# A change to a kernel

A Trainium2 kernel in Tile. Each change is traced through the code before it is run; then its result is given, and at the end why.

## The inputs

From the reference program:

~~~python
D_MODEL = 1024
BATCH = 1
SEQ = 1024
DEPTH = 1
CTX_LEN = 256
GRID_W = 64
MLA_HEADS = 8
NOPE_DIM = 64
ROPE_DIM = 32
V_DIM = 64
QK_DIM = NOPE_DIM + ROPE_DIM
Q_LORA = 256
KV_LORA = 128
MLA_WIDTH = MLA_HEADS * V_DIM
F_GROUPS = 4
F_GROUP_DIM = 128
F_WIDTH = F_GROUPS * F_GROUP_DIM
D_MIX = MLA_WIDTH + F_WIDTH
IN_SPLITS = (Q_LORA, KV_LORA, ROPE_DIM, MLA_WIDTH, F_WIDTH, F_WIDTH)
D_IN = sum(IN_SPLITS)
ROPE_BASE = 10000.0
Q_BLOCK = 128
LN_EPS = 1e-6
DEEPNORM_ALPHA = (2.0 * DEPTH) ** 0.25
DEEPNORM_BETA = (8.0 * DEPTH) ** -0.25
kernel_name = "hybrid_mla_fnet_prefix_block"
_drawn_inputs = setup_inputs
def setup_inputs(seed: int = 0) -> dict:
    key = jax.random.key(seed)
    ks = jax.random.split(key, 20)
    f32 = jnp.float32
    nrm = lambda k, shape, s: jax.random.normal(k, shape, f32) * s
    return {
        "x": nrm(ks[0], (BATCH, SEQ, D_MODEL), 1.0),
        "c": nrm(ks[1], (BATCH, D_MODEL), 1.0),
        "ctx": nrm(ks[2], (BATCH, CTX_LEN, D_MODEL), 1.0),
        "c_ctx": nrm(ks[3], (D_MODEL,), 1.0),
        "w_ada": nrm(ks[4], (DEPTH, D_MODEL, 3 * D_MODEL), 0.5 * D_MODEL ** -0.5),
        "b_ada": nrm(ks[5], (DEPTH, 3 * D_MODEL), 0.02),
        "w_in": nrm(ks[6], (DEPTH, D_MODEL, D_IN), D_MODEL ** -0.5),
        "b_in": nrm(ks[7], (DEPTH, D_IN), 0.02),
        "q_norm_g": 1.0 + nrm(ks[8], (DEPTH, Q_LORA), 0.02),
        "w_q_up": nrm(ks[9], (DEPTH, Q_LORA, MLA_HEADS * QK_DIM), Q_LORA ** -0.5),
        "kv_norm_g": 1.0 + nrm(ks[10], (DEPTH, KV_LORA), 0.02),
        "w_kv_up": nrm(ks[11], (DEPTH, KV_LORA, MLA_HEADS * (NOPE_DIM + V_DIM)), KV_LORA ** -0.5),
        "w_fourier": nrm(ks[12], (DEPTH, F_WIDTH, F_WIDTH), F_WIDTH ** -0.5),
        "b_fourier": nrm(ks[13], (DEPTH, F_WIDTH), 0.02),
        "w_out": nrm(ks[14], (DEPTH, D_MIX, D_MODEL), DEEPNORM_BETA * D_MIX ** -0.5),
        "b_out": nrm(ks[15], (DEPTH, D_MODEL), 0.02),
        "post_ln_g": 1.0 + nrm(ks[16], (DEPTH, D_MODEL), 0.02),
        "post_ln_b": nrm(ks[17], (DEPTH, D_MODEL), 0.02),
    }
def setup_inputs(seed=0):
    import zlib
    import numpy as np
    out = dict(_drawn_inputs(seed))
    spreads = {}
    factors = {'ctx': 8.0,
     'c_ctx': 8.0,
     'b_ada': 8.0,
     'b_in': 8.0,
     'q_norm_g': 8.0,
     'w_q_up': 8.0,
     'kv_norm_g': 8.0,
     'w_kv_up': 3.114,
     'b_fourier': 64.0,
     'b_out': 22.193,
     'post_ln_g': 7.963,
     'post_ln_b': 8.226}
    for name, (base, spread) in spreads.items():
        noise = np.random.default_rng([zlib.crc32(name.encode()), seed]).standard_normal(out[name].shape)
        drawn = base * np.exp(spread * noise) if base else spread * noise
        out[name] = __import__('jax').numpy.asarray(drawn.astype(out[name].dtype))
    for name, factor in factors.items():
        out[name] = (out[name] * factor).astype(out[name].dtype)
    return out
~~~

## The kernel

This version passes the check below. Parts that the changes do not touch are left out, as marked.

~~~python
import math
from contextlib import ExitStack
import numpy as np
import concourse.bass as bass
import concourse.tile as tile
from concourse import mybir
from concourse.masks import make_identity
from concourse._compat import with_exitstack
F32 = mybir.dt.float32
F32R = mybir.dt.float32r
F16 = mybir.dt.float16
BF16 = mybir.dt.bfloat16
# ... lines 13 to 17 left out
PSUM = bass.MemoryType.PSUM
P = 128
D = 1024
T = 1024
TC = 256
HEADS = 8
QK = 96
# ... lines 25 to 33 left out
SEQ = "h0' s S0b f ga S0a P0 S1a P1 S1c S0c m0 l0' gv S1b c0 x1' h1' t0 Ra m1 Rv x0 c1 t1 l1' f ga gv".split()
PVL = eval('[[0,1,2,3,4],[5,6,7,8,9]]')
TABP = eval('(("to", 0),)')
HI_CUTS = (((0, 1280, 'a'),), ((0, 1280, 'a'),))
LO_CUTS = (((0, 1280, 'p'),), ((0, 1280, 'p'),))
RBE = 'p'
GME = 'p'
LAST = {30: "oe h0' S0b S0a P0 S1a P1 S1c S0c m0 l0' S1b c0 x1' T1a' T1b' t0 U1a' T1c' Ra m1 Rv x0 c1 t1 U1b' U1c'".split(),
        31: "x1' E T0a' T0b' P0 U0a' T0c' P1 U0b' U0c' Ra Rv s T1a' T1b' U1a' E T1c' U1b' U1c' s r".split(),
# ... lines 43 to 55 stand in the diff
STEPS = {18: (("w", 0, 0), ("m", 4), ("m", 5)), 21: (("w", 1, 0), ("m", 6), ("m", 7)), 29: (("w", 0, 1),)}
# ... lines 57 to 63 stand in the diff
BP = False
BQ = {"0": False, "1": True, "v": "v"}['0']
BV = False
BACC = {'dynamic_dma_scratch_size': int('1024')}
LIFT = 15.0 * math.log(2.0)
@with_exitstack
def tile_hybrid_block(ctx: ExitStack, tc: tile.TileContext, a, out, dbg=None):
    nc = tc.nc
    const = ctx.enter_context(tc.tile_pool(name="const", bufs=1))
    big = ctx.enter_context(tc.tile_pool(name="big", bufs=NU4))
    small = ctx.enter_context(tc.tile_pool(name="small", bufs=2))
    def u4(shape, dt, name):
        return big.tile(shape, dt, tag="u4", name=name)
# ... lines 77 to 87 stand in the diff
        rest.append((hi, lo, src))
    def lo_v():
        hi, lo, src = rest.pop()
        nc.vector.tensor_tensor(out=lo, in0=src, in1=hi.bitcast(F32), op=ALU.subtract)
    def value(hi):
        return hi.bitcast(F32) if hi.dtype == F32R else hi
    def split_ps(hi, lo, ps, scale=None):
        if scale is None:
            nc.scalar.activation(out=hi, in_=ps, func=AF.Copy)
            nc.vector.tensor_tensor(out=lo, in0=ps, in1=value(hi), op=ALU.subtract)
        else:
            nc.scalar.activation(out=hi, in_=ps, func=AF.Copy, scale=scale)
            nc.vector.scalar_tensor_tensor(out=lo, in0=ps, scalar=scale, in1=value(hi),
                                           op0=ALU.mult, op1=ALU.subtract)
    def rsqrt(y, v, n):
        hv = small.tile([P, n], F32, tag="rs_v", name="rs_v")
        t = small.tile([P, n], F32, tag="rs_t", name="rs_t")
        nc.scalar.activation(out=t, in_=v, func=AF.Sqrt, bias=eps)
        nc.vector.tensor_scalar(out=hv, in0=v, scalar1=EPS, scalar2=-0.5, op0=ALU.add, op1=ALU.mult)
        nc.vector.reciprocal(out=y, in_=t)
        if n == 1:
            nc.vector.scalar_tensor_tensor(out=t, in0=y, scalar=hv, in1=y, op0=ALU.mult, op1=ALU.mult)
        else:
            nc.vector.tensor_tensor(out=t, in0=y, in1=y, op=ALU.mult)
            nc.vector.tensor_tensor(out=t, in0=t, in1=hv, op=ALU.mult)
        nc.vector.scalar_tensor_tensor(out=y, in0=t, scalar=1.5, in1=y, op0=ALU.add, op1=ALU.mult)
    def ln_stats(mv, xt):
        st = small.tile([P, 2, 6], F32, tag="bn", name="bn")
        for i in range(2):
            nc.vector.bn_stats(out=st[:, i, :], in_=xt[:, i * 512:(i + 1) * 512])
        nc.vector.bn_aggr(out=mv, in_=st)
    def dump(name, ap):
        if dbg is not None and name in dbg:
            nc.sync.dma_start(out=dbg[name], in_=ap)
    def mm3(ps, pairs, start=True):
        n = len(pairs)
        for i, (sh, sl, mh, ml) in enumerate(pairs):
            nc.tensor.matmul(ps, lhsT=sh, rhs=mh, start=(start and i == 0), stop=False)
            nc.tensor.matmul(ps, lhsT=sh, rhs=ml, start=False, stop=False)
            nc.tensor.matmul(ps, lhsT=sl, rhs=mh, start=False, stop=(i == n - 1))
    cols = const.tile([P, 51], F32, name="cols")
    nc.sync.dma_start(out=cols, in_=a["cols"])
# ... lines 130 to 135 stand in the diff
    make_identity(nc, ident)
    sel4 = const.tile([P, 4], F32, name="sel4")
    nc.vector.tensor_tensor(out=sel4[:, 0:2], in0=ident[:, 0:2], in1=ident[:, 32:34], op=ALU.add)
    nc.vector.tensor_tensor(out=sel4[:, 2:4], in0=ident[:, 64:66], in1=ident[:, 96:98], op=ALU.add)
    tr_ctx, ps_ctx, start_ctx = ExitStack(), ExitStack(), ExitStack()
    pools["tr"] = tr_ctx.enter_context(tc.tile_pool(name="ps_tr", bufs=3, space=PSUM, reuse_waits="tile"))
    pools["mm"] = ps_ctx.enter_context(tc.tile_pool(name="ps_mm", bufs=5, space=PSUM, reuse_waits="tile"))
    init = start_ctx.enter_context(tc.tile_pool(name="init", bufs=int("18"), reuse_waits="tile"))
    sc32 = init.tile([P, 8, 32], F32, tag="sc32", name="sc32", bufs=1)
# ... lines 145 to 148 left out
    def mm(name):
        return pools["mm"].tile([P, 512], F32, tag="mm", name=name)
# ... lines 151 to 155 left out
    class WBlock:
# ... lines 157 to 161 left out
        def load_half(self, kh):
            raw = i4([P, 4, 256], f"wr{self.col}_{kh}") if self.late else u4([P, 4, 256], F32, f"wr{self.col}_{kh}")
            nc.sync.dma_start(out=raw, in_=w_in[:, 4 * kh:4 * kh + 4, self.col:self.col + 256])
            self.raw[kh] = raw
        def split(self, kh, act=False, k0=0, k1=4):
            if k0 == 0:
                self.parts = (u4([P, 4, 256], F32R, f"wh{self.col}_{kh}"),
                              u4([P, 4, 256], F32R, f"wl{self.col}_{kh}"))
            hi, lo = self.parts
            (split_ps if act else split)(hi[:, k0:k1], lo[:, k0:k1], self.raw[kh][:, k0:k1])
            for k in range(k0, k1):
                self.hi[4 * kh + k] = hi[:, k, :]
                self.lo[4 * kh + k] = lo[:, k, :]
    class WPack:
# ... lines 176 to 186 left out
        def split(self, kh, i, how=None, p0=0, p1=4):
            if p0 == 0:
                self.parts = (u4([P, 4, 256], F32R, f"wh{kh}{i}"), u4([P, 4, 256], F32R, f"wl{kh}{i}"))
            hi, lo = self.parts
            (how or split)(hi[:, p0:p1], lo[:, p0:p1], self.raw[kh, i][:, p0:p1])
            for p in range(p0, p1):
                k, b = divmod(4 * i + p, 3)
                self.blocks[b].hi[4 * kh + k] = hi[:, p, :]
                self.blocks[b].lo[4 * kh + k] = lo[:, p, :]
    mod = const.tile([P, 8, 4], F32, name="mod")
    w_mod = a["w_ada"].rearrange("(k p) (s c) -> p k s c", p=P, s=3)
    GROUPS = [(i,) for i in range(8)]
    ada, ada_ps, ada_rows = {}, {}, {}
    def load_group(g):
        n = P * len(GROUPS[g])
        kk = 512 // n
        c0 = P * GROUPS[g][0]
        for k0 in range(0, 8, kk):
            w = i4([P, kk, 2, n], f"wada{g}_{k0}")
            for j in range(2):
                nc.sync.dma_start(out=w[:, :, j], in_=w_mod[:, k0:k0 + kk, j, c0:c0 + n])
            for i in range(kk):
                ada[g, k0 + i] = w[:, i]
    def ada_mms(g):
        n = P * len(GROUPS[g])
        ps = ada_ps[g] = tr(f"ada{g}")
# ... lines 213 to 217 left out
        row = small.tile([P, 256], F32, tag="h", name="row", bufs=4)
        nc.scalar.activation(out=row[:, 0:n], in_=ps[:, 0:n], func=AF.Copy)
        ada_rows[g] = row
    def ada_out(g):
        row, pt, m = ada_rows[g], ada_ps[g][:, 256:264], len(GROUPS[g])
        for i in range(m):
            nc.tensor.matmul(pt[:, 4 * i:4 * i + 4], lhsT=row[:, i * P:(i + 1) * P], rhs=sel4, start=True, stop=True)
        pv = pt[:, 0:4 * m].rearrange("p (i j) -> p i j", j=4)
        d0 = GROUPS[g][0]
        dts = slice(d0, d0 + m)
        nc.vector.tensor_tensor(out=mod[:, dts, 0:2], in0=pv[:, :, 0:2],
                                in1=bada[:, d0:d0 + m].unsqueeze(2).to_broadcast([P, m, 2]), op=ALU.add)
        nc.vector.scalar_tensor_tensor(out=mod[:, dts, 2:4], in0=pv[:, :, 2:4], scalar=1.0,
                                       in1=bada[:, 8 + d0:8 + d0 + m].unsqueeze(2).to_broadcast([P, m, 2]),
                                       op0=ALU.add, op1=ALU.add)
    def norm_factors(tiles, which, mv=None):
        n = len(tiles)
        if mv is None:
            mv = small.tile([P, n, 2], F32, tag="mv", name=f"mv_{which}")
            for i, t in enumerate(tiles):
                ln_stats(mv[:, i, :], t)
        nm = small.tile([P, n], F32, tag="nm", name=f"nm_{which}")
        nc.vector.tensor_scalar_mul(nm, mv[:, :, 0], -1.0)
        rs = small.tile([P, n], F32, tag="rs", name=f"rs_{which}")
        rsqrt(rs, mv[:, :, 1], n)
        return nm, rs
    def layer_norm(tiles, which, engines=("v",)):
        layer_norm_apply(tiles, norm_factors(tiles, which), engines)
    def layer_norm_apply(tiles, factors, engines=("v",), cs=slice(0, D)):
        nm, rs = factors
        for i, t in enumerate(tiles):
            eng = {"v": nc.vector, "g": nc.gpsimd}[engines[i % len(engines)]]
            eng.tensor_scalar(out=t[:, cs], in0=t[:, cs], scalar1=nm[:, i:i + 1], scalar2=rs[:, i:i + 1],
                              op0=ALU.add, op1=ALU.mult)
    def modulate(tiles, dt, which, hi, lo):
        n = len(tiles) * P
        pt = tr(f"h{which}_{dt}")
# ... lines 255 to 265 left out
    def fm_mms(ps, w, m, half, ks, parts=range(3)):
# ... lines 267 to 273 left out
    def x_tr(half, dt, ts=range(4)):
        if ts[0] == 0:
            xps[half, dt] = tr(f"x{half}_{dt}")
        pt = xps[half, dt]
# ... lines 278 to 312 left out
        ps, hs, bias = fps[g, half], slice(512 * half, 512 * half + 512), bfm[:, 4 + g:5 + g]
# ... lines 314 to 328 left out
    dram = ctx.enter_context(tc.tile_pool(name="dram", bufs=1, space=bass.MemoryType.DRAM))
    gsum = dram.tile([2, 512], F32, name="gsum")
# ... lines 331 to 335 left out
        ps = tr(f"gate{cs[0]}")
# ... lines 337 to 454 left out
    for b in range(1, 4):
# ... lines 456 to 463 left out
        else:
            for k2 in range(4):
# ... lines 466 to 468 left out
                for k in range(2):
                    wt_hi.append(hi[:, k, :])
                    wt_lo.append(lo[:, k, :])
# ... lines 472 to 474 left out
    for t in range(2):
        ct = i4([P, D], f"ctx{t}")
        nc.sync.dma_start(out=ct, in_=a["ctx"][t * P:(t + 1) * P, :])
        c_t.append(ct)
    btm = i4([P, 416], "btm")
    nc.sync.dma_start(out=btm, in_=a["b_in"][:, 0:416].to_broadcast([P, 416]))
# ... lines 481 to 483 left out
    ssq = const.tile([P, 8], F32, name="ssq")
    ssk = const.tile([P, 10], F32, name="ssk")
    rq = const.tile([P, 8], F32, name="rq")
    rk = const.tile([P, 10], F32, name="rk")
    rcos = const.tile([P, 8, 32], F32, name="rcos")
    rsin = const.tile([P, 8, 32], F32, name="rsin")
    nc.sync.dma_start(out=rcos, in_=a["rcos"])
    nc.sync.dma_start(out=rsin, in_=a["rsin"])
    def rope(dst, src, cos, sin, n, eng):
        t2 = small.tile([P, n, 32], F32, tag=f"rope{n}", name="rope", bufs=2 if n == 2 else 3)
        eng.tensor_tensor(out=dst, in0=src, in1=cos, op=ALU.mult)
        for hf in range(2):
            o, s = slice(16 * hf, 16 * hf + 16), slice(16 - 16 * hf, 32 - 16 * hf)
            eng.tensor_tensor(out=t2[:, :, o], in0=src[:, :, s], in1=sin[:, :, o], op=ALU.mult)
        nc.gpsimd.tensor_tensor(out=dst, in0=dst, in1=t2, op=ALU.add)
# ... lines 499 to 502 left out
    def token_tile(t):
        ps = mm(f"tm{t}")
        if t < 8:
            sl = slice(t % 4 * P, (t % 4 + 1) * P)
            mm3(ps[:, 0:416], [(hT[k, t // 4][:, 0, sl], hT[k, t // 4][:, 1, sl], wt_hi[k], wt_lo[k]) for k in range(8)])
            nc.vector.tensor_tensor(out=pt_(t), in0=ps[:, 0:416], in1=btm, op=ALU.add)
        else:
            sl = slice((t - 8) * P, (t - 7) * P)
            mm3(ps[:, 0:256], [(hc_hi[k // 4][:, k % 4, sl], hc_lo[k // 4][:, k % 4, sl],
                                wt_hi[k][:, 160:416], wt_lo[k][:, 160:416]) for k in range(8)])
            nc.vector.tensor_tensor(out=pt_(t)[:, 160:416], in0=ps[:, 0:256], in1=btm[:, 160:416], op=ALU.add)
        sq = small.tile([P, 512], F32, tag="h", name="sq", bufs=4)
# ... lines 515 to 517 left out
    def normalise(t0, t1):
        ts = slice(t0, t1)
        if t0 < 8:
            nc.vector.tensor_scalar_mul(ssq[:, ts], ssq[:, ts], 1.0 / 256)
            rsqrt(rq[:, ts], ssq[:, ts], t1 - t0)
        nc.vector.tensor_scalar_mul(ssk[:, ts], ssk[:, ts], 1.0 / 128)
        rsqrt(rk[:, ts], ssk[:, ts], t1 - t0)
        for t in range(t0, t1):
# ... lines 526 to 528 left out
        for t in range(t0, t1, 2):
# ... lines 530 to 532 left out
            else:
                nc.gpsimd.tensor_scalar(out=dst, in0=src, scalar1=1.0, scalar2=0.0, op0=ALU.mult, op1=ALU.add)
    def latents_t(hf):
        cs = slice(512 * hf, 512 * hf + 512)
        for kt in range(2):
            pt = tr(f"qt{kt}{hf}")
            for i in range(4):
                nc.tensor.transpose(pt[:, i * P:(i + 1) * P], pt_(4 * hf + i)[:, kt * P:(kt + 1) * P], ident)
            split_ps(qT_hi[kt][:, cs], qT_lo[kt][:, cs], pt, scale=qg[:, kt:kt + 1])
        pt = tr(f"ckt{hf}")
        for i in range(4):
            nc.tensor.transpose(pt[:, i * P:(i + 1) * P], pt_(4 * hf + i)[:, 256:384], ident)
        split_ps(ck_hi[:, cs], ck_lo[:, cs], pt, scale=kg)
# ... lines 546 to 553 left out
    for kt in range(2):
        raw = u4([P, 768], F32, f"wqr{kt}")
        nc.sync.dma_start(out=raw, in_=a["w_q_up"][kt * P:(kt + 1) * P, :])
        hi = u4([P, 768], F32R, f"wqh{kt}")
        lo = u4([P, 768], F32R, f"wql{kt}")
        split(hi, lo, raw)
        wq.append((hi, lo))
# ... lines 561 to 573 left out
    dft = const.tile([P, P], F32, name="dft")
# ... lines 575 to 580 left out
    nc.gpsimd.memset(wnr, 0.0)
    for r in range(6):
        r0 = 32 * (r // 2) + 4 * (r % 2)
        nc.sync.dma_start(out=wnr[r0:r0 + 4, :], in_=a["wfn"])
    def map_weights():
        wp = u4([P, 2, 512], F32, "wp")
        wm = u4([P, 2, 512], F32, "wm")
        nc.gpsimd.tensor_tensor(out=wp, in0=wfa, in1=wfr, op=ALU.add)
# ... lines 589 to 596 stand in the diff
        wp_hi, wp_lo, wm_hi, wm_lo = map_weights()
    qps = {}
    def q_mms(t, hg):
        sl = slice(t * P, (t + 1) * P)
        ps = mm(f"qup{t}{hg}")
        cs = slice(384 * hg, 384 * hg + 384)
        mm3(ps[:, 0:384], [(qT_hi[k][:, sl], qT_lo[k][:, sl], wq[k][0][:, cs], wq[k][1][:, cs])
                           for k in range(2)])
        qps[t, hg] = ps
    def q_out(t, hg):
        ps = qps[t, hg]
        pv = ps[:, 0:384].rearrange("p (h d) -> p h d", d=QK)
        nc.scalar.activation(out=q_sb[hg][:, :, t, 0:64], in_=pv[:, :, 0:64], func=AF.Copy)
        rope(q_sb[hg][:, :, t, 64:96], pv[:, :, 64:96], rcos[:, t, :].unsqueeze(1).to_broadcast([P, 4, 32]),
             rsin[:, t, :].unsqueeze(1).to_broadcast([P, 4, 32]), 4, nc.vector)
    with tc.manual_schedule(engines={ET.PE}):
# ... lines 613 to 617 left out
        pt = tr("cktc")
        for i in range(2):
            nc.tensor.transpose(pt[:, i * P:(i + 1) * P], pt_(8 + i)[:, 256:384], ident)
        split_ps(ckc[:, 0, :], ckc[:, 1, :], pt[:, 0:256], scale=kg)
        start_ctx.close()
        mid_ctx = ExitStack()
        pools["e"] = mid_ctx.enter_context(tc.tile_pool(name="epool", bufs=2, reuse_waits="tile"))
        qpool = mid_ctx.enter_context(tc.tile_pool(name="qpool", bufs=2, reuse_waits="tile"))
        q_sb = [qpool.tile([P, 4, 8, QK], F32, tag="q", name=f"q_sb{i}") for i in range(2)]
        def tables(nm, NK):
            tabs = []
            for ty in range(2):
# ... lines 630 to 632 left out
                for hf in range(2):
                    split(hi[:, 2 * hf:2 * hf + 2], lo[:, 2 * hf:2 * hf + 2], raw[:, 2 * hf:2 * hf + 2], nc.gpsimd if (nm, ty) in TABP else None)
                tabs.append([(hi[:, nt], lo[:, nt]) for nt in range(4)])
# ... lines 636 to 644 left out
    if WP == 2:
        wp_hi, wp_lo, wm_hi, wm_lo = map_weights()
    if WP == 1:
        wp_hi, wp_lo, wm_hi, wm_lo = map_weights()
# ... lines 649 to 653 left out
    split(wk[:, 0, :], wk[:, 1, :], wkr[:, 0, :])
# ... lines 655 to 659 left out
    def on_act(f):
        late["a"].append(f) if late["on"] else f()
    def on_dve(f):
        late["v"].append(f) if late["on"] else f()
    def evac(hi, lo, ps, pool, scale=None):
        if not pool:
            sc = 1.0 if scale is None else scale
            on_act(lambda: nc.scalar.activation(out=hi, in_=ps, func=AF.Copy, scale=sc))
            if scale is None:
                on_dve(lambda: nc.vector.tensor_tensor(out=lo, in0=ps, in1=value(hi), op=ALU.subtract))
            else:
                on_dve(lambda: nc.vector.scalar_tensor_tensor(out=lo, in0=ps, scalar=sc, in1=value(hi),
                                                              op0=ALU.mult, op1=ALU.subtract))
# ... lines 673 to 676 left out
        t = small.tile([P, 512], F32, tag="h", name="sp", bufs=4)
# ... lines 678 to 681 left out
        nc.gpsimd.tensor_scalar(out=hi, in0=tv, scalar1=1.0, scalar2=0.0, op0=ALU.mult, op1=ALU.add)
        (nc.vector if pool == "v" else nc.gpsimd).tensor_tensor(out=lo, in0=tv, in1=value(hi), op=ALU.subtract)
    def build_kt(pair, c, pool):
        ms = slice(pair * P, (pair + 1) * P)
        n = 512 if c < 2 else 256
        pt = tr(f"kt{pair}{c}")
        src = ((ck_hi[:, 512 * c:512 * c + 512], ck_lo[:, 512 * c:512 * c + 512]) if c < 2
               else (ckc[:, 0, :], ckc[:, 1, :]))
        mm3(pt[:, 0:n], [(wk[:, 0, ms], wk[:, 1, ms], *src)])
        for e in range(2):
            s = (2 * pair + e) % NSET
            if c < 2:
                hi, lo = KTh[s][0:64, 512 * c:512 * c + 512], KTl[s][0:64, 512 * c:512 * c + 512]
            else:
# ... lines 696 to 709 stand in the diff
                  wv[:, 1, 256 * grp:256 * grp + 256])])
        vt = V[grp, i2 // 2][:, i2 % 2].rearrange("p i h l c -> p (i h) l c")
        evac(vt[:, :, 0, :], vt[:, :, 1, :], pt.rearrange("p (a c) -> p a c", c=64), pool)
    QTs = {}
    def build_qt(h, half, pool):
        pt = tr(f"qh{h}{half}")
        for i in range(4):
            nc.tensor.transpose(pt[0:QK, i * P:(i + 1) * P], q_sb[h // 4][:, h % 4, 4 * half + i, :], ident)
        QT = u4([P, 2, 512], F32R, f"QT{h}{half}")
        evac(QT[0:QK, 0, :], QT[0:QK, 1, :], pt[0:QK, :], pool, -SCALE)
# ... lines 720 to 722 left out
    def key_rope():
        for s in range(NSET):
            KTh.append(u4([P, T], F32R, f"KTh{s}"))
            KTl.append(u4([P, T], F32R, f"KTl{s}"))
            if s == 0:
                c0 = u4([P, 2, 2, TC], F32R, "KTc0")
        KTc.extend([c0[:, 0], c0[:, 1], ckc_k1[:, 1]])
        for hf in range(3):
            n = 4 if hf < 2 else 2
            pt = tr(f"krt{hf}")
            for i in range(n):
                nc.tensor.transpose(pt[0:96, i * P:(i + 1) * P], kr[:, 4 * hf + i, :], ident)
            if hf < 2:
                cs = slice(512 * hf, 512 * hf + 512)
                split_ps(KTh[0][64:96, cs], KTl[0][64:96, cs], pt[64:96, :])
            else:
                split_ps(KTc[0][64:96, 0, :], KTc[0][64:96, 1, :], pt[64:96, 0:256])
# ... lines 740 to 744 left out
    for par in range(2):
        pq = []
        for nt in range(4):
# ... lines 748 to 753 left out
            else:
                if nt % 2 == 0:
                    t2 = pools["e"].tile([P, 2, 2, 2, 4, 64], F32R, tag="ET", name=f"pqs{par}{nt}", bufs=ETB)
                t = t2[:, nt % 2]
            pv = ps.rearrange("p (g t c) -> p t g c", t=2, c=64)
            split_ps(t[:, :, 0], t[:, :, 1], pv)
            pq.append(t.rearrange("p t h g c -> p t h (g c)"))
        pqs.append(pq)
    four = []
    nyq = pools["e"].tile([72, 2, 258], F32R, tag="EH", name="nyq", bufs=EHB)
    nc.gpsimd.memset(nyq.bitcast(F32), 0.0)
    wn = pools["e"].tile([72, 2, 512], F32R, tag="EH", name="wn", bufs=EHB)
    for rows, to in ((slice(0, 64), 0), (slice(64, 72), 1)):
        nc.gpsimd.tensor_scalar(out=wn[rows, to], in0=wnr[rows], scalar1=1.0, scalar2=0.0, op0=ALU.mult, op1=ALU.add)
    nc.vector.tensor_tensor(out=wn[64:72, 0], in0=wnr[64:72], in1=wn[64:72, 1].bitcast(F32), op=ALU.subtract)
# ... lines 769 to 774 left out
    for par, NK in enumerate((258, 256)):
        if WP == 3 and par == 1:
            wp_hi, wp_lo, wm_hi, wm_lo = map_weights()
        if KR == 2 - par:
            first_keys()
        if par == 1:
            tabs.append(tables("to", NK))
# ... lines 782 to 784 left out
        else:
            both = pools["e"].tile([P, 2, 2, 2, NK], F32R, tag="ET", name="ABT1", bufs=ETB)
            AT, BT = both[:, 0], both[:, 1]
        NT_ = nyq[:, par]
        for ty, dst in ((0, AT), (1, BT)):
            tab = tabs[par][ty]
            for gp in range(2):
                ps = mm(f"pd{par}{ty}{gp}")
                cs = slice(P * gp, P * gp + P)
                mm3(ps[:, 0:NK], [(pq[nt][:, ty, 0, cs], pq[nt][:, ty, 1, cs], *tab[nt]) for nt in range(4)])
                split_ps(dst[:, gp, 0, :], dst[:, gp, 1, :], ps[:, 0:NK])
            if ty == 0:
# ... lines 797 to 804 left out
                nc.vector.tensor_tensor(out=NT_[32:40, 0:NK], in0=ps[0:8, 0:NK], in1=value(NT_[0:8, 0:NK]), op=ALU.subtract)
        four.append((AT, BT, NT_))
        if par == 0:
            wsq = small.tile([P, 512], F32R, tag="h", name="wsq", bufs=4)
            nc.scalar.activation(out=wsq, in_=wkr[:, 1, :], func=AF.Square, scale=kg)
            ones = small.tile([P, P], F32R, tag="h", name="ones", bufs=4)
# ... lines 811 to 814 left out
            vscale = const.tile([P, 2, 4], F32, name="vscale")
            vp = vscale[:, 0]
            nc.scalar.activation(out=vp, in_=vnorm[:, 0:8:2], func=AF.Sqrt)
            nc.vector.tensor_scalar(out=vp, in0=vp, scalar1=1e-18, scalar2=2.0 ** -10, op0=ALU.max, op1=ALU.mult)
            nc.vector.tensor_single_scalar(out=vp.bitcast(I32), in_=vp.bitcast(I32), scalar=0x7F800000, op=ALU.bitwise_and)
            nc.vector.reciprocal(out=vscale[:, 1], in_=vp)
        if par == 1:
            vrow = mm("vrow")
            dg = small.tile([P, 512], F32R, tag="h", name="dg", bufs=4)
# ... lines 824 to 826 left out
            nc.vector.tensor_tensor(out=wkr[:, 1, :], in0=wkr[:, 1, :], in1=vrow, op=ALU.mult)
            split(wv[:, 0, :], wv[:, 1, :], wkr[:, 1, :])
    def fourier_out(par, m, alloc):
        AT, BT, NT_ = four[par]
        NK = (258, 256)[par]
        ms = slice(m * P, (m + 1) * P)
        pa, pb = alloc(f"pa{par}{m}"), alloc(f"pb{par}{m}")
        nc.tensor.matmul(pa[:, 0:NK], lhsT=wn[:, 0, ms], rhs=NT_[:, 0:NK], start=True, stop=False)
        mm3(pa[:, 0:NK], [(wp_hi[:, gp, ms], wp_lo[:, gp, ms], AT[:, gp, 0, :], AT[:, gp, 1, :])
                          for gp in range(2)], False)
        mm3(pb[:, 0:NK], [(wm_hi[:, gp, ms], wm_lo[:, gp, ms], BT[:, gp, 0, :], BT[:, gp, 1, :])
                          for gp in range(2)])
        ta = small.tile([P, 512], F32, tag="h", name="ta", bufs=4)
        nc.scalar.activation(out=ta[:, 0:NK], in_=pa[:, 0:NK], func=AF.Identity, bias=bfo[:, m:m + 1])
        mf = mixf[m]
        if par == 0:
            outs = ((slice(0, 513, 2), 0, 257, ALU.subtract), (slice(1022, 512, -2), 1, 256, ALU.add))
        else:
            outs = ((slice(1, 512, 2), 0, 256, ALU.subtract), (slice(1023, 512, -2), 0, 256, ALU.add))
        for ks, r0, r1, op in outs:
            tf = small.tile([P, 512], F32, tag="h", name="tf", bufs=4)
            nc.vector.tensor_tensor(out=tf[:, r0:r1], in0=ta[:, r0:r1], in1=pb[:, r0:r1], op=op)
            nc.gpsimd.tensor_tensor(out=mf[:, ks], in0=tf[:, r0:r1], in1=mf[:, ks], op=ALU.mult)
        return ta
    if KR == 0:
        first_keys()
    for par, NK in enumerate((258, 256)):
        for m in range(4 if par == 0 else 2):
            ta = fourier_out(par, m, mm)
# ... lines 856 to 862 stand in the diff
    class Pair:
        def __init__(self, n):
            self.n, self.h, self.pr = n, n // 4, n % 4
            self.grp, self.e = self.h // 4, self.h % 2
            self.E, self.EH, self.ET = [None, None], [None, None], None
            self.mx = None
            self.po = None
            self.pt = {}
        def q(self, j):
            QT = QTs[self.h, self.pr // 2]
            qs = slice(((2 * self.pr + j) % 4) * P, ((2 * self.pr + j) % 4) * P + P)
            return QT[0:QK, 0, qs], QT[0:QK, 1, qs]
        def s_lat(self, j, c):
            s = self.h % NSET
            if c < 2:
                cs = slice(512 * c, 512 * c + 512)
                k, to = (KTh[s][0:QK, cs], KTl[s][0:QK, cs]), SL[j][:, cs]
            else:
                k, to = (KTc[s][0:QK, 0, :], KTc[s][0:QK, 1, :]), SC[:, 256 * j:256 * j + 256]
            mm3(to, [(*self.q(j), *k)])
        def minimum(self, j, src, dst, c):
            nc.vector.tensor_scalar(out=dst, in0=src, scalar1=0.0, scalar2=3e38, op0=ALU.add, op1=ALU.min,
                                    accum_out=self.mx[:, c:c + 1])
        def max_lat(self, j):
            if j == 0:
                self.mx = small.tile([P, 6], F32, tag="mx", name="mx")
            self.E[j] = u5([P, 1280], F32, "E")
            self.minimum(j, SL[j], self.E[j][:, 0:1024], 2 + j)
        def max_ctx(self, j):
            self.minimum(j, SC[:, 256 * j:256 * j + 256], self.E[j][:, 1024:1280], 4 + j)
        def bias(self, j):
            nc.vector.tensor_scalar(out=self.mx[:, j:j + 1], in0=self.mx[:, 2 + j:3 + j], scalar1=self.mx[:, 4 + j:5 + j],
                                    scalar2=LIFT, op0=ALU.min, op1=ALU.add)
# ... lines 896 to 899 left out
        def hi(self, j):
            self.EH[j] = pools["e"].tile([P, 2, 1280], F16, tag="EH", name="EH", bufs=EHB)
            for c0, c1, eng in HI_CUTS[j]:
                o, i = self.EH[j][:, 0, c0:c1], self.E[j][:, c0:c1]
                if eng == "a":
                    nc.scalar.activation(out=o, in_=i, func=AF.Copy)
                else:
                    {"v": nc.vector, "p": nc.gpsimd}[eng].tensor_scalar(out=o, in0=i, scalar1=1.0, scalar2=0.0,
                                                                        op0=ALU.mult, op1=ALU.add)
        def lo(self, j):
            for c0, c1, eng in LO_CUTS[j]:
                cs = slice(c0, c1)
                {"v": nc.vector, "p": nc.gpsimd}[eng].tensor_tensor(
                    out=self.EH[j][:, 1, cs], in0=self.E[j][:, cs], in1=self.EH[j][:, 0, cs], op=ALU.subtract)
            self.weights_t()
            nc.sync.dma_start(out=self.ET[:, j], in_=self.EH[j].rearrange("p l k -> p (l k)"), transpose=True)
        def weights_t(self):
            if self.ET is None:
                self.ET = pools["e"].tile([P, 2, 20, P], F16, tag="ET", name="ET", bufs=ETB)
        def on_pe(self, j):
            return (self.n, j) in ON_PE
        def e_tr(self, j, c):
            self.weights_t()
            kts = KCUT[c]
            pt = self.pt[j, c] = tr("et")
            for i, kt in enumerate(kts):
                nc.tensor.transpose(pt[:, i * P:(i + 1) * P], self.E[j][:, kt * P:(kt + 1) * P], ident)
        def e_out(self, j, c, what="av"):
            k0, n = KCUT[c][0], len(KCUT[c])
            pt = self.pt[j, c][:, 0:n * P].rearrange("p (k q) -> p k q", q=P)
            hi, lo = self.ET[:, j, k0:k0 + n], self.ET[:, j, 10 + k0:10 + k0 + n]
            if "a" in what:
                nc.scalar.activation(out=hi, in_=pt, func=AF.Copy)
            if "v" in what:
# ... lines 934 to 940 stand in the diff
                for kt in kts:
                    v = V[self.grp, kt // 4][:, kt // 2 % 2, kt % 2, self.h % 4]
                    t, d = 10 * hl + kt, 20
                    e = tiles[:, t:t + d + 1:d, :]
                    if hl == 0:
                        nc.tensor.matmul(po, lhsT=v.rearrange("p l c -> p (l c)"), rhs=e, start=(kt == 0), stop=False)
                    else:
                        g = kt % 2
                        nc.tensor.matmul(po[64 * g:64 * g + 64], lhsT=v[:, 0], rhs=e, start=False,
                                         stop=(kt >= 8), tile_position=(0, 64 * g))
        def pv_top(self):
            mine, other = self.rows()
            self.pvt = small.tile([P, 512], F32, tag="h", name="pvt", bufs=4)
            nc.scalar.activation(out=self.pvt[mine, 0:256], in_=self.po[other, 0:256], func=AF.Copy)
            if RP:
                nc.scalar.activation(out=self.pvt[mine, 256:512], in_=self.po[mine, 0:256], func=AF.Copy)
        def rows(self):
            e = self.e
            return slice(64 * e, 64 * e + 64), slice(64 - 64 * e, 128 - 64 * e)
        def pv_out(self):
            mine, other = self.rows()
            (nc.gpsimd if RP else nc.vector).tensor_tensor(
                out=ats[self.h // 2][mine, 256 * self.pr:256 * self.pr + 256],
                in0=self.pvt[mine, 256:512] if RP else self.po[mine, 0:256], in1=self.pvt[mine, 0:256], op=ALU.add)
    ats, sums, rinv, rbs = {}, {}, {}, {}
    def sum_rows(h):
        rinv[h] = small.tile([P, 8], F32, tag="ri", name="ri", bufs=3)
        nc.vector.reciprocal(out=rinv[h], in_=sums[h])
    def finish_rows(pair, half):
        rb = small.tile([P, 4, 2, 64], F32, tag="h", name="rb", bufs=4)
        for e in range(2):
            o, i = rb[:, :, e, :], rinv[2 * pair + e][:, 4 * half:4 * half + 4].unsqueeze(2).to_broadcast([P, 4, 64])
            if RBE == "a":
                nc.scalar.activation(out=o, in_=i, func=AF.Copy)
            else:
                nc.gpsimd.tensor_scalar(out=o, in0=i, scalar1=1.0, scalar2=0.0, op0=ALU.mult, op1=ALU.add)
        rbs[pair, half] = rb
    def finish_pair(pair, half):
        hs = slice(512 * half, 512 * half + 512)
        rb = rbs[pair, half]
        pt = tr(f"r{pair}{half}")
        for i in range(4):
            nc.tensor.transpose(pt[:, i * P:(i + 1) * P], rb[:, i].rearrange("p a b -> p (a b)"), ident)
        def out():
            nc.vector.scalar_tensor_tensor(out=gm[pair][:, hs], in0=pt, scalar=vscale[:, 0, pair:pair + 1],
                                           in1=gm[pair][:, hs], op0=ALU.mult, op1=ALU.mult)
            {'v': nc.vector, 'p': nc.gpsimd}[GME].tensor_tensor(out=gm[pair][:, hs], in0=ats[pair][:, hs], in1=gm[pair][:, hs], op=ALU.mult)
# ... lines 988 to 990 left out
    def gate_rows():
        g = u4([P, D], F32, "gate")
        for j in range(2):
            nc.sync.dma_start(out=g[:, 512 * j:512 * j + 512], in_=gsum[j:j + 1, :].to_broadcast([P, 512]))
        gate.append(g)
    raws = {}
    def load_wo(kt, alloc=None):
        raws[kt] = alloc(f"wor{kt}") if alloc else u4([P, D], F32, f"wor{kt}")
        nc.sync.dma_start(out=raws[kt], in_=a["w_out"][kt * P:(kt + 1) * P, :])
    def prep(kt, n=1, part=None, how=None):
        part = part or (lambda name: u4([P, D], F32R, name))
        src = mixf[kt - 4] if kt >= 4 else gm[kt]
        cs = [slice(D // n * i, D // n * (i + 1)) for i in range(n)]
# ... lines 1004 to 1023 left out
    def rest_lo():
        while pending:
            hi, lo, raw = pending.pop(0)
            nc.vector.tensor_tensor(out=lo, in0=raw, in1=value(hi), op=ALU.subtract)
    def fo_steps(what, i, c=None):
        tiles = []
        def step(k):
# ... lines 1031 to 1034 left out
            nc.gpsimd.tensor_scalar(out=hi, in0=raw, scalar1=1.0, scalar2=0.0, op0=ALU.mult, op1=ALU.add)
            pending.append((hi, lo, raw))
        return [lambda k=k: step(k) for k in range(2)]
    def fo_whole(what, i, c=None):
        def step():
            rest_lo()
            raw, hi, lo = fo_parts(what, i, c)
            split_ps(hi, lo, raw)
# ... lines 1043 to 1052 stand in the diff
        if not unit["todo"]:
            if not queue:
# ... lines 1055 to 1079 stand in the diff
            return [w[:, c[0]:c[1]] for w in wo[kt]]
        h = c[0] // 512
        return [w[:, c[0] - 512 * h:c[1] - 512 * h] for w in w_fo[kt, h]]
    def out_mms(ps, t, i, cuts=HALVES):
        sl = slice(t * P, (t + 1) * P)
        kt = ORDER[i]
        mh, ml = mix[kt][0][:, sl], mix[kt][1][:, sl]
        for st, j in ((mh, 0), (mh, 1), (ml, 0)):
            for c in cuts:
                apart = c[0] < 512 and t in BESIDE
                if apart and i < 4:
                    continue
                nc.tensor.matmul(ps[c], lhsT=st, rhs=w_of(kt, c)[j], start=(i == 4 * apart and st is mh and j == 0),
                                 stop=(i == 7 and st is ml))
    def po_t(t):
        if t % 4 < 2:
# ... lines 1096 to 1102 stand in the diff
    for h in range(HEADS - 1):
        if h % 2:
            for c in range(3):
                fills[4 * h + FT['k'][c]].append(lambda c=c, p=(h + 1) // 2: build_kt(p, c, BP))
        for hf in range(2):
# ... lines 1108 to 1115 stand in the diff
    fills[FT['g']].append(gate_rows)
    pairs = {n: Pair(n) for n in range(NP)}
    def start_head(h):
        if h % 2 == 0:
            ats[h // 2] = u4([P, T], F32, f"at{h}")
        sums[h] = small.tile([P, 8], F32, tag="sums", name="sums")
    steps, pss = [], {}
    early = [(t, i) for i in range(4) for t in range(2)]
# ... lines 1124 to 1127 left out
    warm = small.tile([P, 1], F32, tag="warm", name="warm")
    nc.scalar.activation(out=warm, in_=ta[:, 0:1], func=AF.Exp, scale=0.0)
    p0 = pairs[0]
    with tc.manual_schedule(engines={ET.PE}):
        VA, VB = eval('(1,3)')
        for i2 in range(VA):
            build_v(0, i2, False)
        p0.s_lat(0, 0)
# ... lines 1136 to 1142 stand in the diff
            p0.max_ctx(0)
        if "t0'" not in SEQ:
            p0.bias(0)
        if "x0'" not in SEQ:
            p0.exp(0)
        if "h0'" not in SEQ and not p0.on_pe(0):
            p0.hi(0)
        if "l0'" not in SEQ and not p0.on_pe(0):
# ... lines 1151 to 1154 left out
        for i2 in range(VB, 3):
            build_v(0, i2, False)
        if "m1'" not in SEQ:
            p0.max_lat(1)
        if "c1'" not in SEQ:
            p0.max_ctx(1)
        if "t1'" not in SEQ:
            p0.bias(1)
        if "x1'" not in SEQ:
            p0.exp(1)
        if "h1'" not in SEQ:
            p0.hi(1)
# ... lines 1167 to 1173 stand in the diff
        for n in range(NP + LAG):
            nxt, prv = pairs.get(n + 1), pairs.get(n - LAG)
            h = n // 4
            if nxt is not None and (n + 1) % 4 == 0:
                start_head((n + 1) // 4)
            fill = fills[n]
            for kt, r, _ in INSIDE:
                if n == r:
# ... lines 1182 to 1184 left out
            for st in STEPS.get(n, ()):
                steps += fo_steps(*st)
# ... lines 1187 to 1190 left out
            for kt, _, r in INSIDE:
                if n == r:
                    steps += prep(kt)
            for op in LAST.get(n, SEQ):
# ... lines 1195 to 1200 left out
                if c in "SmctxhlPRTU" and who is None:
                    continue
                if c in "hlTU" and who.on_pe(k) != (c in "TU"):
                    continue
                if c == "S":
                    for hf in range(3):
                        if len(op) == 2 or op[2] == "abc"[hf]:
                            who.s_lat(k, hf)
# ... lines 1209 to 1216 left out
                elif op == "ga" or op == "gv":
                    for ab in ("a" if op == "ga" else "av"):
# ... lines 1219 to 1229 left out
                elif c == "P":
                    lst = PVL[int(op[1])]
                    who.pv(lst, first=lst[0] == 0, last=lst[-1] == 9)
                elif c == "R":
                    who.pv_out() if op == "Rv" else who.pv_top()
                elif c == "r":
                    sum_rows(HEADS - 1)
                    for hf in range(2):
                        finish_rows(HEADS // 2 - 1, hf)
# ... lines 1239 to 1250 left out
                elif op == "oe":
                    beside_out()
                elif c == "E":
                    if n >= NP - 1 and early:
                        t, i = early.pop(0)
                        done.add((t, i))
# ... lines 1257 to 1267 left out
            if n == NP + LAG - 1:
                for hf in range(2):
                    finish_pair(HEADS // 2 - 1, hf)
# ... lines 1271 to 1275 left out
    tail = ctx.enter_context(tc.tile_pool(name="tail", bufs=8, reuse_waits="tile"))
# ... lines 1277 to 1280 left out
    for kt in range(len(INSIDE), 4):
# ... lines 1282 to 1285 left out
    nc.sync.dma_start(out=bo, in_=a["b_out"].to_broadcast([P, D]))
    nc.gpsimd.tensor_tensor(out=bo, in0=bo, in1=gate[0], op=ALU.mult)
    lng = tl("lng")
    nc.sync.dma_start(out=lng, in_=a["post_ln_g"].to_broadcast([P, D]))
    lnb = tl("lnb")
    nc.sync.dma_start(out=lnb, in_=a["post_ln_b"].to_broadcast([P, D]))
# ... lines 1292 to 1314 left out
    def finish(t, ps):
# ... lines 1316 to 1318 left out
        for c0, c1, more in (((0, 512, acc[t]), (512, D, bo[:, 512:D])) if t in acc else ((0, D, bo),)):
# ... lines 1320 to 1323 left out
        st = small.tile([P, 3, 6], F32, tag="bnf", name="bnf")
# ... lines 1325 to 1360 left out
        ps = po_t(t)
# ... lines 1362 to 1364 left out
    ps = dict(zip(((0, 512), (512, 768), (768, 1024)),
                  (tr("o70"), SC[:, 0:256], SL[0][:, 0:256])))
# ... lines 1367 to 1371 left out
def _constants():
# ... lines 1373 to 1378 left out
    st = np.sin(2 * np.pi * ((c * j) % 128) / 128) * s
# ... lines 1380 to 1432 left out
~~~

## The check

Each version is built for the chip and then run in the instruction-level simulator with its race detector on. The run must end, and the outputs must be finite and agree with the reference within bounds. A version can fail by a data race, a semaphore race, a deadlock, NaN or inf, wrong values, a read of memory that it has not written, or a refusal by the build. The simulator fills memory that was never written with NaN and refuses most reads of bytes that still belong to an earlier tile. Tile gives a tile its slot at its first write; tiles of one tag take their slots in the order in which the code first writes them, while other ready work may be reordered; a deadlock over slots is found when the kernel is built.

## Change 1, to the kernel above

~~~diff
--- before.py
+++ after.py
@@ -43,13 +43,13 @@
         32: "E E s s P0 P1 Ra Rv E E s s".split(),
         33: "E P0 P1 Ra Rv E".split()}
 SEQ_S = "h0' S0b f ga S0a P0 S1a P1 S1c S0c m0 s l0' gv S1b c0 x1' h1' t0 Ra m1 Rv x0 c1 t1 s l1' f ga gv".split()
-SEQ_O = "h0' S0b f ga S0a P0 S1a P1 S1c S0c m0 oe s l0' gv S1b c0 x1' h1' o t0 Ra m1 Rv x0 c1 t1 s l1' f ga gv o".split()
+SEQ_O = "h0' S0b f ga S0a P0 S1a P1 S1c S0c m0 oe s l0' gv S1b c0 x1' h1' o t0 Ra m1 Rv x0 c1 t1 s l1' f ga gv oe o".split()
 for _n in range(18, 22):
     LAST[_n] = SEQ_S
 for _n in range(22, 30):
     LAST[_n] = SEQ_O
 for _n in (22, 23):
-    LAST[_n] = [op for i, op in enumerate(SEQ_O) if op != "o" or i < len(SEQ_O) - 1]
+    LAST[_n] = SEQ_O[:-1]
 LAST[28] = SEQ_O + ["o"]
 BESIDE = (3, 4, 5, 6, 7)
 LOADS = {17: ((0, 0),), 20: ((1, 0),), 28: ((0, 1),), 29: ((1, 1),)}
@@ -57,7 +57,7 @@
 INSIDE = ((0, 31, 32), (1, 31, 33))
 NHI = int('8')
 EB = int('3')
-FT = eval("{'k': [0, 0, 1], 'q': [1, 2], 'r': 4, 'p': [5, 5], 'v': [11, 14, 15, 16, 17], 'g': 33}")
+FT = eval("{'k': [-1, 0, 1], 'q': [1, 2], 'r': 4, 'p': [6, 7], 'v': [13, 15, 15, 16, 17], 'g': 33}")
 ETB = int('3')
 LAG = int('2')
 EHB = int('3')
@@ -77,11 +77,14 @@
     def u5(shape, dt, name):
         return pools["e"].tile(shape, dt, tag="E", name=name, bufs=EB)
     pools = {}
-    def tr(name):
-        return pools["tr"].tile([P, 512], F32, tag="tr", name=name)
+    def tr(name, tag="tr"):
+        return pools["tr"].tile([P, 512], F32, tag=tag, name=name, bufs=NBANKS[tag])
+    def pv_bank(name):
+        return tr(name, "pv")
     def split(hi, lo, src, eng=None):
         nc.gpsimd.tensor_scalar(out=hi, in0=src, scalar1=1.0, scalar2=0.0, op0=ALU.mult, op1=ALU.add)
         (eng or nc.vector).tensor_tensor(out=lo, in0=src, in1=hi.bitcast(F32), op=ALU.subtract)
+    NBANKS = {"tr": 3}
     rest = []
     def hi_v(hi, lo, src):
         nc.vector.tensor_scalar(out=hi, in0=src, scalar1=1.0, scalar2=0.0, op0=ALU.mult, op1=ALU.add)
@@ -130,6 +133,8 @@
     cc, bada, bfm, qg, kg, bfo = (cols[:, c0:c1] for c0, c1 in ((0, 16), (16, 32), (32, 44), (44, 46), (46, 47), (47, 51)))
     lift = const.tile([P, 1], F32, name="lift")
     nc.vector.memset(lift, LIFT)
+    ones1 = const.tile([33, P], F32R, name="ones1")
+    nc.gpsimd.memset(ones1.bitcast(F32), 1.0)
     eps = const.tile([P, 1], F32, name="eps")
     nc.vector.memset(eps, EPS)
     ident = const.tile([P, P], F32, name="ident")
@@ -589,8 +594,8 @@
         nc.gpsimd.tensor_tensor(out=wm, in0=wfa, in1=wfr, op=ALU.subtract)
         wp_hi, wp_lo = u4([P, 2, 512], F32R, "wph"), u4([P, 2, 512], F32R, "wpl")
         wm_hi, wm_lo = u4([P, 2, 512], F32R, "wmh"), u4([P, 2, 512], F32R, "wml")
-        split(wp_hi, wp_lo, wp)
-        split(wm_hi, wm_lo, wm)
+        split(wp_hi, wp_lo, wp, nc.gpsimd)
+        split(wm_hi, wm_lo, wm, nc.gpsimd)
         return wp_hi, wp_lo, wm_hi, wm_lo
     WP = int('1')
     if WP == 0:
@@ -696,14 +701,14 @@
                 hi, lo = KTc[s][0:64, 0, :], KTc[s][0:64, 1, :]
             evac(hi, lo, pt[64 * e:64 * e + 64, 0:n], pool)
     V = {}
-    def build_v(grp, i2, pool):
+    def build_v(grp, i2, pool, alloc=tr):
         if grp == 0 and i2 % 2 == 0:
             V[grp, i2 // 2] = u4([P, 2, 2, 4, 2, 64], F16, f"V{grp}{i2}")
         elif i2 == 0:
             v = qpool.tile([P, 5, 2, 4, 2, 64], F16, tag="q", name="V1")
             for i in range(0, 5, 2):
                 V[grp, i // 2] = v[:, i:min(i + 2, 5)]
-        pt = tr(f"v{grp}{i2}")
+        pt = alloc(f"v{grp}{i2}")
         for i in range(2):
             mm3(pt[:, 256 * i:256 * i + 256],
                 [(ck(2 * i2 + i, 0), ck(2 * i2 + i, 1), wv[:, 0, 256 * grp:256 * grp + 256],
@@ -856,7 +861,8 @@
     ps_ctx.close()
     tr_ctx.close()
     at_ctx = ExitStack()
-    pools["tr"] = at_ctx.enter_context(tc.tile_pool(name="ps_tr2", bufs=3, space=PSUM, reuse_waits="tile"))
+    pools["tr"] = at_ctx.enter_context(tc.tile_pool(name="ps_tr2", bufs=2, space=PSUM, reuse_waits="tile"))
+    NBANKS.update(tr=2, pv=1)
     ps_s = at_ctx.enter_context(tc.tile_pool(name="ps_s", bufs=1, space=PSUM, reuse_waits="tile"))
     SL = [ps_s.tile([P, 1024], F32, tag=f"SL{j}", name=f"SL{j}") for j in range(2)]
     SC = ps_s.tile([P, 512], F32, tag="SC", name="SC")
@@ -934,7 +940,7 @@
                 nc.vector.tensor_tensor(out=lo, in0=pt, in1=hi, op=ALU.subtract)
         def pv(self, kts, first=False, last=False):
             if first:
-                self.po = tr("pv")
+                self.po = pv_bank("pv")
             po = self.po[:, 0:256]
             tiles = self.ET.rearrange("p j t q -> p (j t) q")
             for hl in range(2):
@@ -1043,10 +1049,14 @@
         return [step]
     gb = []
     def gate_half():
-        g = u4([P, 2, 512], F32, "gb")
-        nc.sync.dma_start(out=g[:, 0], in_=gsum[0:1, :].to_broadcast([P, 512]))
-        nc.sync.dma_start(out=g[:, 1], in_=a["b_out"][:, 0:512].to_broadcast([P, 512]))
-        gb.append(g)
+        g = u4([P, 2, 512], F32R, "gb")
+        nc.sync.dma_start(out=g[:, 0].bitcast(F32), in_=gsum[0:1, :].to_broadcast([P, 512]))
+        b = small.tile([P, 512], F32, tag="h", name="b", bufs=4)
+        nc.sync.dma_start(out=b[0:1], in_=a["b_out"][:, 0:512])
+        hi, lo = g[0:1, 1], g[32:33, 1]
+        nc.gpsimd.tensor_scalar(out=hi, in0=b[0:1], scalar1=1.0, scalar2=0.0, op0=ALU.mult, op1=ALU.add)
+        nc.gpsimd.tensor_tensor(out=lo, in0=b[0:1], in1=value(hi), op=ALU.subtract)
+        gb.append((g[:, 0].bitcast(F32), hi, lo))
     acc, unit = {}, {"ps": None, "todo": [], "out": []}
     queue = list(BESIDE)
     def beside():
@@ -1055,25 +1065,26 @@
                 return
             t = queue.pop(0)
             unit["ps"] = tr(f"fo{t}")
-            unit["todo"] = [(t, kt, j) for kt in range(4, 8) for j in range(3)]
-        for _ in range(4):
+            unit["todo"] = [(t, 0, 0), (t, 0, 1)] + [(t, kt, j) for kt in range(4, 8) for j in range(3)]
+        for _ in range(min(5, len(unit["todo"]))):
             t, kt, j = unit["todo"].pop(0)
+            if kt == 0:
+                r = slice(32 * j, 32 * j + 1)
+                nc.tensor.matmul(unit["ps"], lhsT=ones1[r, :], rhs=gb[0][1 + j], start=(j == 0), stop=False)
+                continue
             sl = slice(t * P, (t + 1) * P)
             st, w = mix[kt][j // 2][:, sl], w_fo[kt, 0][j % 2]
-            nc.tensor.matmul(unit["ps"], lhsT=st, rhs=w, start=(kt == 4 and j == 0), stop=(kt == 7 and j == 2))
+            nc.tensor.matmul(unit["ps"], lhsT=st, rhs=w, start=False, stop=(kt == 7 and j == 2))
         if not unit["todo"]:
             unit["out"].append((t, unit["ps"]))
     def beside_out():
         while unit["out"]:
             t, ps = unit["out"].pop(0)
-            if not acc:
-                nc.gpsimd.tensor_tensor(out=gb[0][:, 1], in0=gb[0][:, 1], in1=gb[0][:, 0], op=ALU.mult)
             i = BESIDE.index(t)
             if i % 2 == 0:
                 unit["acc"] = u4([P, 2, 512], F32, f"acc{i}")
             acc[t] = unit["acc"][:, i % 2]
-            nc.vector.tensor_tensor(out=acc[t], in0=ps, in1=gb[0][:, 0], op=ALU.mult)
-            nc.gpsimd.tensor_tensor(out=acc[t], in0=acc[t], in1=gb[0][:, 1], op=ALU.add)
+            nc.vector.tensor_tensor(out=acc[t], in0=ps, in1=gb[0][0], op=ALU.mult)
     HALVES = ((0, 512), (512, 1024))
     def w_of(kt, c):
         if kt < 4:
@@ -1096,7 +1107,7 @@
             return {c: SL[t % 4][:, c[0]:c[1]] for c in HALVES}
         if t % 4 == 2:
             return {c: tr(f"o{t}{c[0]}") for c in HALVES}
-        return {HALVES[0]: SC, HALVES[1]: tr(f"o{t}")}
+        return {HALVES[0]: SC, HALVES[1]: pv_bank(f"o{t}")}
     NP = 4 * HEADS
     fills = {n: [] for n in range(NP + LAG)}
     fills[0] = [lambda: build_qt(0, 1, False)] + [lambda i2=i2: build_v(0, i2, False) for i2 in range(3, 5)]
@@ -1108,8 +1119,8 @@
             fills[4 * h + FT['q'][hf]].append(lambda hf=hf, h1=h + 1: build_qt(h1, hf, BQ))
         if h % 2:
             p = h // 2
-            fills[4 * h + FT['r']].append(lambda p=p: (finish_rows(p, 0), finish_rows(p, 1)))
             for hf in range(2):
+                fills[4 * h + FT['r'] + hf].append(lambda hf=hf, p=p: finish_rows(p, hf))
                 fills[4 * h + FT['p'][hf]].append(lambda hf=hf, p=p: finish_pair(p, hf))
     for i, n in enumerate(FT['v']):
         fills[n].append(lambda i=i: build_v(1, i, BV))
@@ -1136,7 +1147,7 @@
         p0.s_lat(0, 1)
         p0.s_lat(0, 2)
         for i2 in range(VA, VB):
-            build_v(0, i2, False)
+            build_v(0, i2, False, (tr, pv_bank)[i2 % 2])
         if "m0'" not in SEQ:
             p0.max_lat(0)
         if "c0'" not in SEQ:
@@ -1167,7 +1178,7 @@
         if "l1'" not in SEQ:
             p0.lo(1)
         for m in range(2, 4):
-            fourier_out(1, m, tr)
+            fourier_out(1, m, lambda name: tr(name, "pv" if name[:2] == "pa" else "tr"))
     for m in range(4):
         dump(f"mixf{m}", mixf[m])
     with tc.manual_schedule(engines={{'P': ET.PE, 'V': ET.DVE, 'A': ET.Activation, 'G': ET.Pool, 'S': ET.SP}[c] for c in MAN}):
~~~

### Trace

1. The hunks, in order.
   - `SEQ_O` gains `oe` before its last `o`, and `LAST[22]`, `LAST[23]` drop the last `o`.
   - `FT` moves the fills k, p and v.
   - `tr` gains a tag and `NBANKS`; `pv_bank` uses tag `pv`.
   - `ones1` is a new [33, 128] F32R constant.
   - `map_weights` subtracts on GpSimd.
   - `build_v` takes `alloc`.
   - `ps_tr2` becomes tag `tr` with 2 banks and tag `pv` with 1.
   - `pv` uses `pv_bank`.
   - `gate_half` writes the bias as two F32R rows, at partitions 0 and 32 of `gb`.
   - `beside` starts each unit with two one-row matmuls and takes five per call; `beside_out` loses its add.
   - `po_t` uses the pv bank for t % 4 == 3.
   - `finish_rows` is split over two trips.
   - The start-up `build_v` and `fourier_out` calls choose tags.

2. PSUM space. `ps_tr2` holds 2 + 1 banks, `SL0` and `SL1` two each, and `SC` one, so 3 + 4 + 1 = 8. `NBANKS.update(tr=2, pv=1)` stands before the new pool's first tile, and the first pool reads `{"tr": 3}`, its old count. No bank is added.

3. Count of `o` calls. A unit has 2 + 12 = 14 matmuls, taken as 5, 5, 4, so three calls. Five units need 15. Trips 22 and 23 give one each, 24 to 27 two each, 28 three, 29 two: 2 + 8 + 3 + 2 = 15. `min(5, len(...))` stops the last call at four. The last unit ends at the close of trip 29, and `LAST[30]` begins with `oe`.

4. Can two tr banks starve?
   - The first unit ends at the middle `o` of 24; the late `oe` empties it before the next `tr(f"fo{t}")`.
   - The second ends at the close of 25 and is emptied by the middle `oe` of 26. The first `f` of 26 comes earlier, with `finish_pair(2,0)` needing the other bank. If one `f` runs one fill, that bank is free. The lines of `f` are left out. The old table put three fills at 25, two pairs and a QT, with two banks free besides pv, so one at a time fits.
   - At 28 the fourth unit ends and the fifth opens at once, so both tr banks are held. `fills[29]` is empty: the last q fills are 25 and 26, and the last p fill is 27. The `oe` of 29 frees one.
   - At 30, `T1a'` and `T1b'` hold two, with pv apart.
   No cycle appears in the printed order.

5. The pv bank. `P0` opens it, and `Ra` and `Rv` read it in the same trip before the next `P0`. In the start-up, `build_v(0,1)` takes pv and `build_v(0,2)` takes tr. `pa` takes pv and `pb` takes tr; `pa` for m = 3 waits for the activation into `ta` of m = 2. That activation depends on earlier PE work only.

6. Fill -1. For h = 1 it is trip 3, for h = 3 trip 11, for h = 5 trip 19. `KTc` has three entries, which suggests NSET = 3; pair 1 then writes sets 2 and 0. Does head 0 still read set 0 at trip 3? The unprimed `S` steps score pair n + 1, since p0's scores are made before the loop. Head 0's pair 3 is scored in trip 2, so the write follows. Trip 11 writes sets 1 and 2; head 2's last scores were in trip 10. Trip 19 writes sets 0 and 1; head 4's last scores were in trip 18.

7. V and rows. V group 1 is finished at 17, and the first PV of pair 16 runs at 16 + 2 = 18. V1's q slot needs q_sb[0], last read by `build_qt(3,1)` at 10, before 13. Trip 13 now has three fills; trip 0 already has three. `finish_rows(p, 0)` at 8 precedes `finish_pair(p, 0)` at 10, and hf = 1 at 9 precedes 11. Head 1's last PV is at 9. Two `rb` tiles live together, as before.

8. Bias data. The DMA writes `b[0:1]` before both GpSimd reads. `hi` is g[0:1, 1] and `lo` is g[32:33, 1]; nothing reads the other partitions of that half. Only `g[:, 0]` is read over 128 partitions, and the DMA fills it. Lo's output starts at partition 32 while its inputs start at 0; the Trainium skill does not say whether GpSimd may shift a start so. `ones1` is fully set through `bitcast(F32)`. Arithmetic: (mm + b) * gate equals the old mm * gate + b * gate, so the removed add is covered.

9. The new matmuls: `r = slice(32 * j, 32 * j + 1)`, `lhsT=ones1[r, :]`, `rhs=gb[0][1 + j]`. For j = 0 both operands start at partition 0, for j = 1 at partition 32. The Trainium skill's TensorE page takes the row tile from the operands' start partition and says matmuls in different row groups run concurrently, about 4 ns apart. Each streams 512 columns. So the first is on row tile 0 and the second on row tile 32, issued next to each other with no instruction between.

10. Does anything order these two writes? Both go to `unit["ps"]`, one bank, all four quadrants (M = 128). The PSUM page states that different row tiles may not access one bank at the same time and that software must synchronise them; two such writes into one bank × quadrant were measured to raise the collision error. Tile gives two TensorE instructions queue order only, which is not enough across row tiles. In-order completion does not separate writes that overlap in time. `stop=False` and `start=(j == 0)` add no wait. The suspicion stands for all five units.

11. Could the tiles be the whole array, with K = 1 padded? A start at partition 32 cannot be the full-height tile at row 0, so j = 1 is row tile 32. Whether j = 0 is a 32-row or a larger tile is chosen by the builder, which is not printed. A full-height j = 0 would share row group 32 with j = 1 and come first. Nor is it printed how an F32R operand is tiled.

12. The remaining places. `po_t(2)` takes both tr banks and `po_t(3)` the pv bank. `o70` waits for `finish(6)`, whose reads depend on earlier PE work. `map_weights` on GpSimd reads SBUF only.

13. Weighing: schedule, slots and values hold as far as printed. The fault met first is the pair of one-row matmuls from row tiles 0 and 32 into one PSUM bank with nothing but queue order between them, a bank conflict. The doubt is the tile size chosen for j = 0 and whether the check models this overlap. The forecast is a race on the bank of `fo3`.

Verdict before the run: it fails with a data race (chance of passing: 42 in 100).

### Result

The version failed with a data race.

~~~text
PsumBankConflict: PSUM bank conflict (core 0): PE WRITE(fo3_4509) and the earlier PE WRITE(fo3_4509) both use PSUM bank 1, partitions 0-31, and nothing orders them: the earlier instruction is PE instruction #2903 and engine PE is only synchronized with PE instructions through #2840. PSUM collision: two Tensor Engine matmuls from different row tiles (stationary operands at SBUF partitions 0 and 32, tiling mode 32x128) write the same PSUM bank quadrant (partitions 0-127 and 0-127) without ordering. The PE array runs different row tiles of one tiling mode concurrently; on trn2 this is NRT error 1004 (PSUM_COLLISION) at 4 or more fp32 columns per matmul and silently wrong sums at 1-2 columns.
Prior Instruction I-4510 :  PE Matmult wait:S[DVE_49]>=526 out=[dt.float32@fo3_4509_set:[[512, 128], [1, 512]]] in=[dt.float32r@gb_4356_set+512:[[1024, 1], [1, 512]], dt.float32r@ones1_68_set:[[128, 1], [1, 128]]] start_tensor_calc=True stop_tensor_calc=False tile_size=(32, 128) tile_position=(0, 0) 
Current Instruction I-4511 :  PE Matmult out=[dt.float32@fo3_4509_set:[[512, 128], [1, 512]]] in=[dt.float32r@gb_4356_set+33280:[[1024, 1], [1, 512]], dt.float32r@ones1_68_set+4096:[[128, 1], [1, 128]]] start_tensor_calc=False stop_tensor_calc=False tile_size=(32, 128) tile_position=(32, 0) 
~~~

## Trying a fix

Steps 9 and 10 found this fault: I-4510 and I-4511 are the j = 0 and j = 1 bias matmuls, at tile positions (0, 0) and (32, 0), both writing `fo3_4509`. A single matmul over rows 0 to 32 with the rows between zeroed removes the unordered pair.

~~~diff
--- before.py
+++ after.py
@@ -1054,8 +1054,9 @@
         b = small.tile([P, 512], F32, tag="h", name="b", bufs=4)
         nc.sync.dma_start(out=b[0:1], in_=a["b_out"][:, 0:512])
+        nc.gpsimd.memset(g[0:32, 1].bitcast(F32), 0.0)
         hi, lo = g[0:1, 1], g[32:33, 1]
         nc.gpsimd.tensor_scalar(out=hi, in0=b[0:1], scalar1=1.0, scalar2=0.0, op0=ALU.mult, op1=ALU.add)
         nc.gpsimd.tensor_tensor(out=lo, in0=b[0:1], in1=value(hi), op=ALU.subtract)
-        gb.append((g[:, 0].bitcast(F32), hi, lo))
+        gb.append((g[:, 0].bitcast(F32), g[0:33, 1]))
     acc, unit = {}, {"ps": None, "todo": [], "out": []}
     queue = list(BESIDE)
@@ -1066,10 +1067,9 @@
             t = queue.pop(0)
             unit["ps"] = tr(f"fo{t}")
-            unit["todo"] = [(t, 0, 0), (t, 0, 1)] + [(t, kt, j) for kt in range(4, 8) for j in range(3)]
+            unit["todo"] = [(t, 0, 0)] + [(t, kt, j) for kt in range(4, 8) for j in range(3)]
         for _ in range(min(5, len(unit["todo"]))):
             t, kt, j = unit["todo"].pop(0)
             if kt == 0:
-                r = slice(32 * j, 32 * j + 1)
-                nc.tensor.matmul(unit["ps"], lhsT=ones1[r, :], rhs=gb[0][1 + j], start=(j == 0), stop=False)
+                nc.tensor.matmul(unit["ps"], lhsT=ones1[0:33, :], rhs=gb[0][1], start=True, stop=False)
                 continue
             sl = slice(t * P, (t + 1) * P)
~~~

One matmul with K = 33 adds hi, lo and 31 zero rows, so no second row tile writes the bank. The memset stops at partition 32, so the Pool write of lo does not overlap it. Thirteen matmuls go as 5, 5, 3, still three calls per unit. No tile or bank is added. The risks are the change from a shorter tile to the full array, and a later fault that this stop hid; a pass is more likely. Chance of passing: 76 in 100.

The patched version passed the check.

The pass confirms that one matmul over `ones1[0:33, :]` and `g[0:33, 1]` removes the conflict and leaves outputs within bounds; the patched version was not run on a chip. It cures the fault: both bias rows enter through one instruction, so the pair that the message names is gone. The tile size of the K = 33 matmul is not printed, so the try's "full array" is not shown; its operands start at partition 0, as the `lhsT` slices of the unit's other matmuls do. Both bias rows stay, at the price of a memset, and a unit has 13 matmuls instead of 14. No hunk was tested alone.

## Why change 1 failed

The deciding rule is on the Trainium skill's PSUM page: different row tiles may not access one bank at the same time, and software must order them. Before the change, each unit held only 128-partition matmuls and GpSimd added the bias, so queue order was enough. A chip was exposed too: by that page such writes raise error 1004. This kernel was not run on a chip.

The trace in hindsight. Steps 9 and 10 decided it.

Step 1 lists the dropped last `o` of `LAST[22]` and `LAST[23]` as part of the change, but the old filter dropped it too; what these two trips gain is the late `oe`.

The result settles step 11: j = 0 was a 32-row tile, not full height.

Steps 4 and 6 leaned on left-out lines: the body of `f`, and NSET, which was guessed from `KTc`. Step 4 also miscounts the old schedule: at the first `f` of its trip 25 there were not "two banks free besides pv", since `fo3` had ended after the only `oe` of 24 and `fo4` was already open.

Step 8's doubt about a GpSimd output starting at partition 32 from inputs at 0 is lightened: the patched version keeps that line and passed the simulator.

To carry over. When a change adds matmuls whose operands start at different partitions and that write the same quadrant of one PSUM bank, accumulating or not, check whether they are different row tiles of one tiling mode: TensorE queue order alone does not separate those writes.
